# A change to a kernel

A Trainium2 kernel in raw Bass. Each change is traced through the code before it is run; then its result is given, and at the end why.

## The inputs

From the reference program:

~~~python
D_MODEL = 2048
BATCH = 1
SEQ = 256
DEPTH = 1
A_HEADS = 16
A_KV_HEADS = 4
A_HEAD_DIM = 64
A_GROUP = A_HEADS // A_KV_HEADS
WINDOW = 128
A_BLOCK = 128
A_Q_WIDTH = A_HEADS * A_HEAD_DIM
A_KV_WIDTH = A_KV_HEADS * A_HEAD_DIM
N_BUCKETS = 32
MAX_DISTANCE = 128
B_HEADS = 4
B_KEY_DIM = 128
B_VAL_DIM = 256
B_QK_WIDTH = B_HEADS * B_KEY_DIM
B_V_WIDTH = B_HEADS * B_VAL_DIM
B_GATE_RANK = 16
B_GATE_TAU = 16.0
B_CHUNK = 64
D_FF = -(-(8 * D_MODEL) // (3 * 256)) * 256
EPS = 1e-6
NEG_INF = -1e30
IN_SPLITS = (A_Q_WIDTH, A_KV_WIDTH, A_KV_WIDTH,
             B_QK_WIDTH, B_QK_WIDTH, B_V_WIDTH, B_GATE_RANK, B_V_WIDTH,
             D_MODEL, D_MODEL)
IN_WIDTH = sum(IN_SPLITS)
CHUNK = 64
Q_BLOCK = 128
CONV_WIDTH = 1024
CONV_K = 3
MLA_HEADS = 16
Q_LORA = 512
KV_LORA = 512
QK_NOPE = 128
QK_ROPE = 64
V_HEAD = 128
MLA_WIDTH = MLA_HEADS * V_HEAD
ROPE_THETA = 10000.0
MEM_TOKENS = 256
MEM_HEADS = 4
MEM_HEAD_DIM = 256
MEM_WIDTH = MEM_HEADS * MEM_HEAD_DIM
def setup_inputs(seed=0):
    out = dict(first_inputs(seed))
    for name, value in second_inputs(seed + 1).items():
        if name != "x":
            out[name + "_2"] = value
    return out
def setup_inputs(seed=0):
    import zlib
    import numpy as np
    out = dict(_drawn_inputs(seed))
    spreads = {}
    factors = {'norm_mix_g': 3.198,
     'sinks': 20.586,
     'b_gate': 3.283,
     'gla_norm_g': 7.158,
     'norm_ffn_g': 3.615,
     'norm_g_2': 4.453,
     'mla_q_norm_g_2': 39.067,
     'mla_kv_norm_g_2': 45.684,
     'mla_qn_nope_g_2': 40.134,
     'mla_qn_rope_g_2': 56.894,
     'mla_kn_nope_g_2': 42.416,
     'mla_kn_rope_g_2': 60.505,
     'mem_norm_g_2': 36.856,
     'mem_qn_g_2': 38.818,
     'mem_kn_g_2': 44.351}
    for name, (base, spread) in spreads.items():
        noise = np.random.default_rng([zlib.crc32(name.encode()), seed]).standard_normal(out[name].shape)
        drawn = base * np.exp(spread * noise) if base else spread * noise
        out[name] = __import__('jax').numpy.asarray(drawn.astype(out[name].dtype))
    for name, factor in factors.items():
        out[name] = (out[name] * factor).astype(out[name].dtype)
    return out
~~~

## The kernel

This version passes the check below. Parts that the changes do not touch are left out, as marked.

~~~python
from contextlib import ExitStack, contextmanager
import numpy as np
import concourse.bass as bass
from concourse import mybir
ALU = mybir.AluOpType
ACT = mybir.ActivationFunctionType
AX = mybir.AxisListType
F32 = mybir.dt.float32
F32R = mybir.dt.float32r
I32 = mybir.dt.int32
P = 128
S = 256
T = S // P
D = 2048
KT = D // P
CW = 512
# ... lines 17 to 59 left out
def shape_constants():
# ... lines 61 to 71 left out
    at, cols, o = {}, [], 0
    for name, a in parts.items():
# ... lines 74 to 76 left out
        cols.append(a)
    return at, np.ascontiguousarray(np.concatenate(cols, 1))
# ... lines 79 to 89 left out
class Count:
    def __init__(self):
        self.n, self.i, self.stride = 0, None, 0
    def at(self, k=0):
        v = self.n + k
        return v if self.i is None else v + self.i * self.stride
    def next(self, by=1):
        self.n += by
        return self.at()
    def rounds(self, size, k=0):
        v = (self.n + k) // size
        return v if self.i is None else v + self.i * (self.stride // size)
# ... lines 102 to 108 left out
        for c, by in counts.items():
            c.i, c.stride = i, by
        yield i
        for c, by in counts.items():
            assert c.n - starts[c] == by, (c.n - starts[c], by)
    for c, by in counts.items():
        c.i, c.stride, c.n = None, 0, starts[c] + n * by
def need(eng, sem, value):
    if isinstance(value, int) and value <= 0:
        return
    eng.wait_ge(sem, value)
# ... lines 120 to 126 left out
def segments():
# ... lines 128 to 132 left out
    out += [one("qa", "A", 0, KT, "w_in", C1["qa"]), one("qa", "A", 0, KT, "w_in", C1["qa"] + CW)]
    out += [one("kva", "A", 0, KT, "w_in", C1["ka"])]
    out += [one("qb", "A", 0, KT, "w_in", C1["qb"]), one("kb", "A", 0, KT, "w_in", C1["kb"])]
    out += [one("vb", "A", 0, KT, "w_in", C1["vb"] + k * CW) for k in range(2)]
    out += [one("ob", "A", 0, KT, "w_in", C1["ob"] + k * CW) for k in range(2)]
    out += [one("glow", "A", 0, KT, "w_in", C1["glow"], w=RANK, per=16)]
    for ks in ((0, 1, 2), (3,)):
        out += [one("gate_a", "A", 0, KT, "w_in", C1["ga"] + k * CW) for k in ks]
        out += [one("proj_a", "B", 0, 8, "w_proj_a", k * CW) for k in ks]
    out += [pairs("gate_b", "A", 0, KT, "w_in", C1["gb"]), *(one("proj_b", "B", 8, 8, "w_proj_b", k * CW) for k in range(4))]
    out += [one("w_out", "A", 0, KT, "w_out", k * CW) for k in range(4)]
    out += [("ffn_up", FF // CW, [Chunk("ffn_gate", "B", 0, KT, 2, CW, "w_ffn_gate", 0, CW),
                                  Chunk("ffn_up", "B", 0, KT, 2, CW, "w_ffn_up", 0, CW)])]
    out += [one("mem_k", "A", 0, KT, "w_mem_kv_2", k * CW) for k in range(2)]
    out += [one("mem_v", "A", 0, KT, "w_mem_kv_2", EH * ED + k * CW) for k in range(2)]
    out += [("ffn_down", 2, [Chunk("ffn_down", "B", 0, FT, 1, GRAN, "w_ffn_down", 0, GRAN)])]
    for h in range(2):
        out += [one("ez", "A", 0, KT, "w_in_2", C2["ez"] + h * CW), one("eq", "A", 0, KT, "w_in_2", C2["eq"] + h * CW)]
        out += [one("ge", "A", 0, KT, "w_in_2", C2["ge"] + k * CW) for k in (2 * h, 2 * h + 1)]
    out += [pairs("mem_out", "B", 8, 8, "w_mem_out_2", 0)]
    out += [one("cq", "A", 0, KT, "w_in_2", C2["cq"])]
    out += [one("kr", "A", 0, KT, "w_in_2", C2["kr"], w=DR, per=8)]
    out += [one("ckv", "A", 0, KT, "w_in_2", C2["ckv"])]
    for h in range(2):
        for n in ("cg", "u", "bg", "cz"):
            out += [one(n, "A", 0, KT, "w_in_2", C2[n] + h * CW)]
    mla = []
    for k in range(4):
        mla += [Chunk("uq", "B", 8, 4, 2, 384, "w_uq_2", k * 384, 4 * 384), Chunk("ukv", "B", 12, 4, 2, CW, "w_ukv_2", k * CW, 4 * CW)]
        j = k // 2
        if k % 2 == 0:
            mla += [Chunk("mz", "A", 0, KT, 2, CW, "w_in_2", C2["mz"] + j * CW, 2 * CW)]
        else:
            mla += [Chunk("gc", "A", 0, KT, 2, CW, "w_in_2", C2["gc"] + j * CW, 2 * CW),
                    Chunk("conv_out", "B", 0, 8, 2, CW, "w_conv_out_2", j * CW, 2 * CW)]
    out += [("mla", 2, mla)]
    out += [one("gm", "A", 0, KT, "w_in_2", C2["gm"] + k * CW) for k in range(4)]
    out += [one("mla_out", "B", 0, KT, "w_mla_out_2", k * CW) for k in range(4)]
    out += [one("w_o", "A", 0, KT, "w_o_2", k * CW) for k in range(4)]
    return out
FIRST = ("ob", "gate_a", "gate_b")
GATED = {"ob": "silu", "gate_a": "sigmoid", "ge": "sigmoid", "mz": "silu", "gc": "sigmoid", "gm": "sigmoid"}
TIMES = ("proj_a",)
SECOND = ("ez", "ge", "cz", "mz", "gc", "gm")
FG = FT // 4
GM_FIRST, GM_BACK = 3, (3, 3, 3, 3, 3, 2, 2, 2)
MLA_BACK = ((3, 2, 2, 1), (4, 3, 3, 2))
SWA_BACK = [(3, 2, 1)] * (AKV * T - 1) + [(3, 1, 2)]
def build(nc, ap, out, scratch):
    SEG = segments()
    ALL = [(c, k) for _, n, cs in SEG for k in range(n) for c in cs]
    with ExitStack() as ctx:
        def sb(name, shape, dt=F32):
            return ctx.enter_context(nc.sbuf_tensor(name, shape, dt))
        def sem(name):
            return ctx.enter_context(nc.semaphore(name))
        raw = sb("raw", [P, RAW, GRAN])
        w_hi = sb("w_hi", [P, SPL, GRAN], F32R)
        w_lo = sb("w_lo", [P, SPL, GRAN], F32R)
        w_hi32 = w_hi[:].bitcast(F32)
        XH = {n: sb(f"x_hi_{n}", [P, KT, S], F32R) for n in "AB"}
        XL = {n: sb(f"x_lo_{n}", [P, KT, S], F32R) for n in "AB"}
        xres = sb("xres", [P, T, D])
        stage = sb("stage", [P, 4, CW])
        work = sb("work", [P, 2048])
        etmp = sb("etmp", [P, T, CW])
        arena = sb("arena", [P, 54 * 256])
        cst = sb("cst", [P, CONST.shape[1]])
        gcol = sb("gcol", [P, NG])
        rope_g = sb("rope_g", [P, 2, DR])
        cs = sb("cs", [P, T, 2, 32])
        sinks = sb("sinks_sb", [P, AH])
# ... lines 205 to 249 left out
        silz = area(32, 16).rearrange("p (k t n) -> p k t n", k=4, t=T)
# ... lines 251 to 265 left out
        kr_two, fold = area(48, 1), arena[:, 49 * 256:49 * 256 + DR]
        fin_sq = area(4, 4)
        squared = area(16, 8).rearrange("p (k t n) -> p k t n", k=2, t=T)
        ezs = area(32, 4).rearrange("p (t n) -> p t n", t=T)
        eq_squares = area(0, 4).rearrange("p (t n) -> p t n", t=T)
        eqT = area(36, 2).rearrange("p (k s) -> p k s", k=2)
        grow_first, grow = arena[0:GAINS[0][1], 0:P], arena[0:NG - GAINS[0][1], P:2 * P]
        x_squared = area(24, 16).rearrange("p (k t n) -> p k t n", k=4, t=T)
        turns_at = area(52, 0.75).rearrange("p (k n) -> p k n", k=3)
        r_one, r_one_half = sm[:, 64:66], sm[:, 66:68]
        r_final, r_two_half = sm[:, 108:110], sm[:, 112:114]
        r_half, r_square = sm[:, 114:116], sm[:, 116:118]
        r_mem, r_mem_half = sm[:, 118:120], sm[:, 120:122]
        r_two, r_two_square, r_two_square_half = sm[:, 122:124], sm[:, 124:126], sm[:, 126:128]
        def cols(x, k):
            return x[:, k] if len(x.shape) == 4 else x[:, :, k * CW:(k + 1) * CW]
        acc = [ctx.enter_context(nc.psum_tensor(f"acc{i}", [P, T, 512], F32)) for i in range(2)]
        bankt = ctx.enter_context(nc.psum_tensor("banks", [P, 4, 512], F32))
        landed = [sem(f"landed{i}") for i in range(RAW)]
        hi_done, lo_done = sem("hi_done"), sem("lo_done")
        w_used = sem("w_used")
        acc_free = [sem("acc_free0"), sem("acc_free1")]
        unit_src, unit_done, unit_free = sem("unit_src"), sem("unit_done"), sem("unit_free")
        act_req, act_done = sem("act_req"), sem("act_done")
        step = sem("step")
        astep = sem("astep")
        x_in = [sem(f"x_in{k}") for k in range(4)]
        c_in, g_in, small_in = sem("c_in"), sem("g_in"), sem("small_in")
        ident_in, first_gain_in = sem("ident_in"), sem("first_gain_in")
        b_in, b_row, b_ready = sem("b_in"), sem("b_row"), sem("b_ready")
        gla_in, mem_in, fin_in = sem("gla_in"), sem("mem_in"), sem("fin_in")
        squares_done = sem("squares_done")
        x_split, ff_split, part_done = sem("x_split"), sem("ff_split"), sem("part_done")
        scored = sem("scored")
        stored = sem("stored")
        out_ready = sem("out_ready")
        block = ctx.enter_context(nc.Block())
        def weight_src(c, g, i):
            w = ap[c.weight]
            col = c.col if c.step == 0 else c.col + i * c.step
            v = w.rearrange("(k p) n -> p k n", p=P)[:, g * c.per:(g + 1) * c.per, :]
            return v[:, :, bass.ds(col, c.w)]
        @block.sync
        def _(sp):
            def x_quarter(k):
                sp.dma_start(cols(xres, k), cols(ap["x"].rearrange("(t p) n -> p t n", p=P), k)).then_inc(x_in[k], 16)
            def constants():
                sp.dma_start(cst[:, P:], ap["const"][:, P:]).then_inc(c_in, 16)
                o = 0
                for nm, rows in GAINS[1:]:
                    sp.dma_start(grow[o:o + rows, :], ap[nm].rearrange("(r p) -> r p", p=P)).then_inc(g_in, 16)
                    o += rows
                sp.dma_start(onehot, ap["onehot"]).then_inc(b_in, 16)
                sp.dma_start(rel_b, ap["rel_bias"]).then_inc(b_in, 16)
                sp.dma_start(bmask, ap["bias_mask"]).then_inc(b_in, 16)
                sp.dma_start(sinks[:], ap["sinks"].rearrange("(a n) -> a n", a=1).to_broadcast([P, AH])).then_inc(small_in, 16)
                sp.dma_start(rope_g[:, 0, :], ap["mla_qn_rope_g_2"].rearrange("(a n) -> a n", a=1).to_broadcast([P, DR])).then_inc(small_in, 16)
# ... lines 323 to 329 stand in the diff
                    need(sp, lo_done, G.at(1 - RAW))
                    s = G.slot(RAW)
# ... lines 332 to 337 stand in the diff
                        constants()
                def body(i):
                    for c in chunks:
                        for g in range(c.grans):
                            granule(c.per * c.w, weight_src(c, g, i), c.per)
                if n <= 2:
                    for i in range(n):
                        body(i)
                else:
                    with engine_loop(sp, n, {G: sum(c.grans for c in chunks)}) as i:
                        body(i)
                if name == "kva":
                    sp.wait_ge(b_ready, 16)
                    for q in range(0, P, BCOPY):
                        shifted = bass.AP(scratch.tensor, P - 1 - q, [[BIASW, BCOPY], [P * (BIASW + 1), AH], [1, 2 * P]])
                        sp.dma_start(bias_t[q:q + BCOPY], shifted).then_inc(b_ready, 16)
            for k in range(3):
                sp.wait_ge(out_ready, k + 1)
                sp.dma_start(out.rearrange("(t p) n -> p t n", p=P)[:, :, k * CW:(k + 1) * CW],
                             xres[:, :, k * CW:(k + 1) * CW]).then_inc(stored, 16)
            for t in range(T):
                sp.wait_ge(out_ready, 4 + t)
                sp.dma_start(out[t * P:(t + 1) * P, 3 * CW:], xres[:, t, 3 * CW:]).then_inc(stored, 16)
            sp.wait_ge(stored, 16 * 5)
        @block.tensor
        def _(pe):
            G, C, U, XS = Count(), Count(), Count(), Count()
            mm = pe.matmul
            def granule(c, g, bank, first_k=0, last_k=None):
                pe.wait_ge(lo_done, G.at(1))
                s = G.slot(SPL)
# ... lines 369 to 381 left out
                G.n += 1
            def stacked(c):
                w = c.w
                o = acc[C.slot(2)][:, 0, 0:S]
                for g in range(c.grans):
                    pe.wait_ge(lo_done, G.at(1))
                    both = w_hi[:, G.slot(SPL), 0:2 * c.per * w].rearrange("p (k n) -> p k n", k=c.per)
                    for k in range(c.per):
                        kt = g * c.per + k
                        mm(o[0:2 * w], both[:, k, :], XH["A"][:, kt, :], start=(kt == 0), stop=False, skip_group_check=True)
                        last = mm(o[0:w], both[:, k, 0:w], XL["A"][:, kt, :], start=False, stop=(kt == KT - 1), skip_group_check=True)
                    last.then_inc(w_used, 1)
                    G.n += 1
# ... lines 395 to 417 left out
            def back(k):
                for c, g in behind[0:k]:
                    if g == 0:
                        need(pe, acc_free[C.slot(2)], C.rounds(2))
                        if c.name in late:
                            late.remove(c.name)
                            activations()
                    if c.stacked:
                        stacked(c)
                    else:
                        granule(c, g, C.slot(2))
                    if g == c.grans - 1:
                        C.next()
                del behind[0:k]
# ... lines 432 to 434 left out
            def unit(fill, taken=False):
                pe.wait_ge(unit_src, U.at(1))
                if taken:
                    pe.wait_ge(unit_free, U.at())
                need(pe, unit_free, U.at(-3))
                u = U.slot(4)
                last = fill(bankt[:, u, :], stage[:, u, :])
                last.then_inc(unit_done, 1)
                U.n += 1
# ... lines 444 to 456 left out
            def turn_from(v, c0):
                def fill(b, s):
                    for k in range(2):
                        for t in range(T):
                            last = tr(b[:, (2 * k + t) * P:(2 * k + t + 1) * P], v[:, t, c0 + k * P:c0 + (k + 1) * P])
                    return last
                return fill
            def turn_quarter(v):
                unit(turn_from(v, 0))
                unit(turn_from(v, 256))
            def with_turn(c, v, waits=()):
                need(pe, acc_free[C.slot(2)], C.rounds(2))
                for g in range(c.grans):
                    if g in waits:
                        activations()
                    if g == 2:
                        turn_quarter(v)
                    granule(c, g, C.slot(2))
                C.n += 1
            def product_and_turn(name, total, into):
                one(name)
                for k in range(3):
                    with_turn(next_one(name), cols(total, k))
                with_turn(next_one(into), cols(total, 3), (0, 2, 4, 6))
            def turn_x(k):
                pe.wait_ge(x_in[k], 16)
                turn_quarter(cols(xres, k))
# ... lines 484 to 490 stand in the diff
            for g in range(c.grans):
                activations()
                granule(c, g, C.slot(2))
                if g in (0, 2, 4):
                    turn_x(g // 2 + 1)
            C.n += 1
            pe.wait_ge(c_in, 16)
            pe.wait_ge(g_in, 16 * (len(GAINS) - 1))
            unit(lambda b, s: tr(b[:, 0:NG - GAINS[0][1]], grow))
            pe.wait_ge(b_in, 16 * 3)
            unit(lambda b, s: mm(b[0:AH, 0:BIASW], rel_b, onehot, start=True, stop=True))
            for name in ("qa", "kva"):
                one(name)
                for _ in range(4):
                    unit(lambda b, s: turn_four(b, s, 2))
            background("qb", "kb", "vb", "vb", "ob", "ob", "glow")
            back(2)
            for _ in range(2):
                unit(turn_four)
            back(1)
            for g in range(AKV):
                for b in range(T):
                    nk = (b + 1) * P
# ... lines 514 to 600 left out
            for k in range(3):
                with_turn(next_one("w_out"), cols(xres, k))
            with_turn(chunks[0], cols(xres, 3), (0, 2, 4, 6))
            chunk(chunks[1])
            def ffn_pair(mem=None):
# ... lines 606 to 608 left out
                if mem is None:
                    chunk(chunks[1])
                else:
                    with_turn(chunks[1], cols(memx, mem))
# ... lines 613 to 631 left out
            def down_step(o, k, s, quarters, first, last):
                for t in range(T):
                    xh, xl = XH["B"][:, k, t * P:(t + 1) * P], XL["B"][:, k, t * P:(t + 1) * P]
# ... lines 635 to 640 left out
            def down_pass(o, part):
                for j in range(FG):
                    FS.n += 1
                    pe.wait_ge(ff_split, FS.n)
                    if part and j in (2, 3):
                        turn_quarter(cols(xres, j - 2))
                    b = 4 * ((part * FG + j) % 2)
                    end = j == FG - 1
                    for k in range(2 if part and end else 4):
                        pe.wait_ge(lo_done, G.at(1))
                        down_step(o, b + k, G.slot(SPL), (0, 1), j == 0 and k == 0, end and k == 3).then_inc(w_used, 1)
                        G.n += 1
                if part:
                    pe.wait_ge(lo_done, G.at(2))
                    down_step(o, b + 2, G.slot(SPL), (0,), False, False)
                    down_step(o, b + 3, G.slot(SPL, 1), (0,), False, True).then_inc(part_done, 1)
                    for k in (2, 3):
                        down_step(o, b + k, G.slot(SPL), (1,), False, k == 3).then_inc(w_used, 1)
                        G.n += 1
# ... lines 660 to 665 left out
            def first_mem_gate(c):
                need(pe, acc_free[C.slot(2)], C.rounds(2))
                for g in range(c.grans):
                    if g in (0, 2, 4, 6):
                        activations()
                    if g in (2, 3):
                        turn_quarter(cols(xres, g))
# ... lines 673 to 723 left out
            def with_pair(name, at, more=None, v=None):
                c = find(name)
                need(pe, acc_free[C.slot(2)], C.rounds(2))
                for g in range(c.grans):
                    if g == at:
                        if v is None:
                            unit(turn_pair)
                            unit(turn_pair)
                        else:
                            turn_quarter(v)
# ... lines 734 to 752 left out
            for h in range(2):
# ... lines 754 to 756 left out
                turn_quarter(cgt)
# ... lines 758 to 760 left out
            def mla_pair(ks, uq, ukv, *others, turn=False):
                chunk(uq)
                chunk(ukv)
                if turn:
                    turn_quarter(side2)
# ... lines 766 to 783 left out
                for h, t, o in both:
                    rows = slice(h * DR, (h + 1) * DR)
                    last = mm(o, qrT[rows, t * P:(t + 1) * P], krT[rows, 0:(t + 1) * P], start=False, stop=(t == T - 1),
                              skip_group_check=True)
                    if t == T - 1:
                        last.then_inc(unit_done, 1)
                U.n += 2
                back(ks[2])
                for h in range(2):
                    def fill(bk, s, h=h):
                        for k in range(3):
                            last = tr(bk[:, k * P:(k + 1) * P], work[:, h * 384 + k * P:h * 384 + (k + 1) * P])
                        return last
                    unit(fill)
                back(ks[3])
                def fill(bk, s):
                    for h in range(2):
                        for t in range(T):
                            o = bk[:, t * 256 + h * DV:t * 256 + (h + 1) * DV]
                            for k in range(t + 1):
                                last = mm(o, work[:, 1024 + h * 384 + (t + k) * P:1024 + h * 384 + (t + k + 1) * P],
                                          kvv[:, k, h * DV:(h + 1) * DV], start=(k == 0), stop=(k == t))
                    return last
                unit(fill, taken=True)
            for k in range(4):
                o = 7 * (k % 2)
                mla_pair(MLA_BACK[0], *chunks[o:o + 3])
                mla_pair(MLA_BACK[1], *chunks[o + 3:o + 7], turn=(k == 0))
            background("gm", "gm", "gm")
            back(GM_FIRST)
            for p in range(KT // 2):
                unit(turn_from(cols(silz, p // 2), (p % 2) * 256))
                back(GM_BACK[p])
            one("gm")
            activations()
            product_and_turn("mla_out", merged2, "w_o")
            for _ in range(2):
                one("w_o")
            c = next_one("w_o")
            first = c.grans - 2
            need(pe, acc_free[C.slot(2)], C.rounds(2))
            for g in range(first):
                granule(c, g, C.slot(2))
            pe.wait_ge(lo_done, G.at(2))
            for t in range(T):
                for g in range(2):
                    hi, lo = (w[:, G.slot(SPL, g), :].rearrange("p (k n) -> p k n", k=c.per) for w in (w_hi, w_lo))
                    for k in range(c.per):
                        kt = (first + g) * c.per + k
                        xh, xl = XH[c.x][:, kt, t * P:(t + 1) * P], XL[c.x][:, kt, t * P:(t + 1) * P]
                        o = acc[C.slot(2)][:, t, :]
                        mm(o, xh, hi[:, k, :], start=False, stop=False)
                        mm(o, xh, lo[:, k, :], start=False, stop=False)
                        last = mm(o, xl, hi[:, k, :], start=False, stop=(kt == KT - 1))
                last.then_inc(part_done, 1)
        class Walk:
            def __init__(self, eng):
                self.eng = eng
                self.G, self.E, self.C, self.U, self.R = Count(), Count(), Count(), Count(), Count()
# ... lines 843 to 874 left out
            def back(self, k):
                n = min(SPL - self.lead, self.most)
                if len(self.finished) > 1 or (self.finished and self.behind and self.behind[0].grans < SPL):
                    while self.finished:
                        self.take(self.finished.pop(0))
                self.ahead(n)
                while self.finished:
                    self.take(self.finished.pop(0))
                self.most -= n
                self.lead += n - k
                assert self.lead >= 0
                for _ in range(k):
                    self.left -= 1
                    if self.left == 0:
                        self.finished.append(self.behind.pop(0))
                        self.left = self.behind[0].grans if self.behind else 0
# ... lines 891 to 902 left out
        def _(act):
# ... lines 904 to 909 left out
            def split(c):
                s, r, n = W.G.slot(SPL), W.G.slot(RAW), c.per * c.w
                act.wait_ge(landed[r], (W.G.rounds(RAW) + 1) * 16)
                need(act, w_used, W.G.at(1 - SPL))
# ... lines 914 to 919 left out
                W.G.n += 1
            W.split = split
            def split_unit(dst, kt, gain=None):
                act.wait_ge(unit_done, W.U.at(1))
                b = W.bank()
                act.wait_ge(act_req, W.R.at(1))
                if gain is None:
                    ins = act.activation(XH[dst][:, kt:kt + 2, :].rearrange("p k s -> p (k s)"), b, ACT.Copy)
                else:
                    for k in range(2):
                        ins = act.activation(XH[dst][:, kt + k, :], b[:, k * S:(k + 1) * S], ACT.Copy,
                                             scale=gcol[:, gain + k:gain + k + 1])
                ins.then_inc(act_done, 1)
                W.R.next()
                W.U.n += 1
            def norm_split(dst, kt0, kts, gain):
                for p in range(kts // 2):
                    split_unit(dst, kt0 + 2 * p, gain + 2 * p)
            def product_and_turn(dst, gain=None):
                for k in range(4):
                    plain()
                    W.some(1)
                    for p in range(2):
                        split_unit(dst, 4 * k + 2 * p, None if gain is None else gain + 4 * k + 2 * p)
# ... lines 944 to 948 left out
            def half_tanh(dst, c):
                a = acc[W.C.slot(2)]
                half = r_half if c.name == "ffn_gate" else r_two_half if c.name in SECOND else r_one_half
                assert half is not r_one_half or c.name in FIRST
# ... lines 953 to 968 left out
            def gated(*into):
                for dst in into or (None,):
                    W.split_next()
                    if dst is None:
# ... lines 973 to 980 left out
                    w, o = width(h)
                    act.activation(x[:, o:o + w], x[:, o:o + w], ACT.Exp, bias=sm[:, 16 + h:17 + h],
                                          accum_out=sm[:, 24 + h:25 + h]).then_inc(act_done, 1)
                    W.R.next()
            def take(c):
                if GATED.get(c.name) == "silu":
                    evac_tanh(c)
                elif c.name in GATED:
                    evac_gate(places.pop(0), c)
                done_chunk(c)
            W.take = take
            places = [cols(merged1, k) for k in range(3)]
            skip_units(1)
            W.next, W.part = 1, 0
            W.ahead(1)
            for k, ahead in enumerate((2, 2, 2, 1)):
                for kt in (4 * k, 4 * k + 2):
                    split_unit("A", kt, GCOL["norm_mix_g"] + kt)
                W.ahead(ahead)
            def x_squares(ks):
                for k in ks:
                    for t in range(T):
# ... lines 1003 to 1008 stand in the diff
            skip_units(1)
            act.wait_ge(b_row, 1)
            copies = bass.AP(scratch.tensor, 0, [[P * (BIASW + 1), AH], [BIASW + 1, BCOPY], [1, BIASW]])
            act.dma_start(copies, bias_row.unsqueeze(1).to_broadcast([AH, BCOPY, BIASW])).then_inc(b_ready, 16)
            skip_units(1)
            plain()
            skip_units(4)
            plain()
            skip_units(4)
            W.background(7)
            W.back(2)
            skip_units(2)
            W.back(1)
            for g in range(AKV):
                for b in range(T):
                    W.back(SWA_BACK[g * T + b][0])
                    skip_units(2)
                    nk = (b + 1) * P
                    softmax(4, lambda h, nk=nk: (nk, h * nk))
                    act.wait_ge(act_req, W.R.at(1))
                    act.activation(sm[:, 32:36], sm[:, 28:32], ACT.Exp).then_inc(act_done, 1)
                    W.R.next()
# ... lines 1031 to 1042 left out
                    act.activation(XH["B"][:, 2 * g:2 * g + 2, b * P:(b + 1) * P],
# ... lines 1044 to 1076 left out
            for h in range(BH):
# ... lines 1078 to 1085 left out
                split_unit("B", 8 + 2 * h)
            W.back_end()
            gated(cols(merged1, 3))
            plain()
            gated(*(cols(side1, k) for k in range(4)))
            product_and_turn("A")
            act.dma_start(memx, ap["mem_2"].rearrange("(t p) n -> p t n", p=P)).then_inc(mem_in, 16)
            product_and_turn("B", GCOL["norm_ffn_g"])
            def ffn_pass(units=2, mem=None):
# ... lines 1095 to 1097 left out
                if mem is not None:
                    for kt in (4 * mem, 4 * mem + 2):
                        split_unit("A", kt, GCOL["mem_norm_g_2"] + kt)
# ... lines 1101 to 1116 left out
            def hidden_split(j):
# ... lines 1118 to 1121 left out
                for k in range(4):
                    ins = act.activation(XH["B"][:, b + k, :], ffT[:, o + k, :], ACT.Copy)
# ... lines 1124 to 1133 left out
            for j in range(FG + 1, 2 * FG):
                hidden_split(j)
                W.ahead(4)
                if j in (FG + 2, FG + 3):
                    for kt in (4 * (j - FG - 2), 4 * (j - FG - 2) + 2):
                        split_unit("A", kt, GCOL["norm_final_g"] + kt)
# ... lines 1140 to 1143 left out
            for k in (2, 3):
                for kt in (4 * k, 4 * k + 2):
                    split_unit("A", kt, GCOL["norm_final_g"] + kt)
                for t in range(T):
                    ins = act.activation(squared[:, k - 2, t, :], xres[:, t, k * CW:(k + 1) * CW], ACT.Square,
# ... lines 1149 to 1151 left out
            places += [cols(merged2, k) for k in range(4)]
            for h2 in range(2):
# ... lines 1154 to 1160 left out
                for hh in range(2):
# ... lines 1162 to 1170 left out
                    for t in range(T):
                        o = slice(t * 256, (t + 1) * 256)
# ... lines 1173 to 1180 left out
                    split_unit("B", 8 + 4 * h2 + 2 * hh)
                W.back_end()
            plain(4)
            def conv_split(h):
                for p in range(2):
                    act.wait_ge(act_req, W.R.at(1))
                    kt = 4 * h + 2 * p
                    act.activation(XH["B"][:, kt:kt + 2, :].rearrange("p k s -> p (k s)"), cvT[h][:, p * 512:(p + 1) * 512],
# ... lines 1189 to 1194 left out
            for p in range(2):
                split_unit("B", 8 + 2 * p, GCOL["mla_q_norm_g_2"] + 2 * p)
            plain()
            W.more()
            for p in range(2):
                split_unit("B", 12 + 2 * p, GCOL["mla_kv_norm_g_2"] + 2 * p)
# ... lines 1201 to 1244 left out
                W.back(ks[1])
                for dst, n, g in ((qnT, 512, "mla_qn_nope_g_2"), (knT, 512, "mla_kn_nope_g_2")):
                    evac_unit(dst.rearrange("p h s -> p (h s)"), n, gcol[:, GCOL[g]:GCOL[g] + 1])
                evac_unit(qrT, S)
                W.back(ks[2])
                skip_units(2)
                for h in range(2):
                    act.wait_ge(scored, SC.next())
                    for t in range(T):
                        k, o = 2 * h + t, h * 384 + t * P
                        ins = act.activation(work[:, o:o + (t + 1) * P], work[:, o:o + (t + 1) * P], ACT.Exp,
                                             bias=sm[:, 16 + k:17 + k], accum_out=sm[:, 24 + k:25 + k])
                    ins.then_inc(unit_src, 1 + h)
                W.back(ks[3])
                for h in range(2):
                    evac_unit(work[:, 1024 + h * 384:1024 + (h + 1) * 384], 384)
                W.ahead(4)
                W.back_end()
                skip_units(1)
            for i in range(2):
                for pr in range(4):
                    mla_pair(i, pr)
            W.background(3)
            places += [cols(side3, k) for k in range(3)]
            W.back(GM_FIRST)
            for p in range(KT // 2):
                W.back(GM_BACK[p])
                split_unit("B", 2 * p)
            W.back_end()
            gated(cols(side3, 3))
            product_and_turn("A")
            plain(4)
        @block.vector
        def _(dve):
            W = Walk(dve)
            V = Count()
            XS = Count()
            SRC, REQ, SQ = Count(), Count(), Count()
            def split(c):
                s, r, n = W.G.slot(SPL), W.G.slot(RAW), c.per * c.w
                dve.wait_ge(hi_done, W.G.at(1))
                if c.stacked:
                    both = "p (k d n) -> p k d n"
                    ins = dve.tensor_tensor(w_hi[:, s, 0:2 * n].rearrange(both, d=2, n=c.w)[:, :, 1, :],
                                            raw[:, r, 0:n].rearrange("p (k n) -> p k n", n=c.w),
                                            w_hi32[:, s, 0:2 * n].rearrange(both, d=2, n=c.w)[:, :, 0, :], ALU.subtract)
                else:
                    ins = dve.tensor_tensor(w_lo[:, s, 0:n], raw[:, r, 0:n], w_hi32[:, s, 0:n], ALU.subtract)
                ins.then_inc(lo_done, 1)
                W.G.n += 1
            W.split = split
            def tell(sem_):
                dve.sem_inc(sem_, 1)
# ... lines 1298 to 1342 left out
            def turn_and_split(dst, kt0, kts, gain, fill, back=()):
                n, lag = kts // 2, 2
                for p in range(n + lag):
# ... lines 1346 to 1351 left out
                    if p >= lag:
                        low_part(dst, kt0 + 2 * (p - lag), None if gain is None else gain + 2 * (p - lag), asked=not back)
# ... lines 1354 to 1356 left out
            def low_part(dst, kt, gain=None, asked=False):
                if not asked:
                    ask_high()
                dve.wait_ge(unit_done, W.U.at(1))
                b = W.bank()
                dve.wait_ge(act_done, W.R.next())
                hi, lo = XH[dst], XL[dst]
                if gain is None:
                    TT(lo[:, kt:kt + 2, :].rearrange("p k s -> p (k s)"), b,
                            hi[:, kt:kt + 2, :].rearrange("p k s -> p (k s)").bitcast(F32), ALU.subtract).then_inc(unit_free, 1)
                    dve.wait_ge(unit_free, W.U.next())
                else:
                    for k in range(2):
                        ins = STT(lo[:, kt + k, :], b[:, k * S:(k + 1) * S], gcol[:, gain + k:gain + k + 1],
                                  hi[:, kt + k, :].bitcast(F32), ALU.mult, ALU.subtract)
                    ins.then_inc(unit_free, 1)
                    dve.wait_ge(unit_free, W.U.next())
# ... lines 1374 to 1383 left out
            def turned_quarter(dst, k, gain=None, meanwhile=None):
# ... lines 1385 to 1391 left out
                for p in range(2):
                    kt = 4 * k + 2 * p
                    low_part(dst, kt, None if gain is None else gain + kt, asked=True)
                activations()
            def product_and_turn(dst, total, side):
                for k in range(4):
                    take_add_times(cols(total, k), cols(side, k))
# ... lines 1399 to 1427 left out
            def take_silu(dst, c=None):
                if c is None:
# ... lines 1430 to 1492 left out
            dve.sem_inc(unit_src, 1 + KT // 2)
            SRC.n += 1 + KT // 2
# ... lines 1495 to 1498 left out
            dve.sem_inc(act_req, KT // 2)
            REQ.n += KT // 2
            W.next, W.part = 1, 0
            W.ahead(1)
            for k, ahead in enumerate((2, 2, 2, 1)):
                for kt in (4 * k, 4 * k + 2):
                    low_part("A", kt, GCOL["norm_mix_g"] + kt, asked=True)
# ... lines 1506 to 1509 left out
            def other_gains():
# ... lines 1511 to 1513 left out
                two = gcol[:, GCOL["norm_final_g"]:GCOL["norm_final_g"] + KT]
                TT(two, two, gcol[:, GCOL["norm_g_2"]:GCOL["norm_g_2"] + KT], ALU.mult).then_inc(step, 1)
# ... lines 1516 to 1583 left out
            for g in range(AKV):
                for b in range(T):
# ... lines 1586 to 1631 left out
                    if (g, b) == (AKV - 1, T - 1):
# ... lines 1633 to 1635 left out
                        places += [cols(merged1, k) for k in range(3)]
# ... lines 1637 to 1642 left out
                    half = [x["B"][:, 2 * g:2 * g + 2, b * P:(b + 1) * P] for x in (XL, XH)]
# ... lines 1644 to 1711 left out
            for h in range(BH):
# ... lines 1713 to 1750 left out
                low_part("B", 8 + 2 * h, asked=(h == BH - 1))
# ... lines 1752 to 1754 left out
            take_times(cols(merged1, 3))
# ... lines 1756 to 1758 left out
            for k in range(4):
                take_add(cols(xres, k))
                turned_quarter("B", k, GCOL["norm_ffn_g"], meanwhile=lambda: row_part(xres, k))
# ... lines 1762 to 1773 left out
            def ffn_pass(i, first=False, mem=None):
                if mem is not None:
# ... lines 1776 to 1780 left out
                if mem is not None:
# ... lines 1782 to 1793 left out
                if mem is not None:
                    for kt in (4 * mem, 4 * mem + 2):
                        low_part("A", kt, GCOL["mem_norm_g_2"] + kt, asked=True)
# ... lines 1797 to 1800 left out
                if mem is not None:
# ... lines 1802 to 1880 left out
            take_scaled(cols(memv, 0), r_mem_half)
            def hidden_split(j, meanwhile=None):
                if j >= 2:
                    dve.wait_ge(w_used, W.G.at(-4))
                ask_high()
                if meanwhile is not None:
# ... lines 1887 to 1889 left out
                for k in range(4):
                    ins = TT(XL["B"][:, b + k, :], ffT[:, o + k, :], XH["B"][:, b + k, :].bitcast(F32), ALU.subtract)
# ... lines 1892 to 1894 left out
            def square_parts(k):
                g = fin_g[:, k * CW:(k + 1) * CW]
                for t in range(T):
                    v = xres[:, t, k * CW:(k + 1) * CW]
# ... lines 1899 to 1904 left out
            take_scaled(cols(memv, 1), r_mem_half)
# ... lines 1906 to 1911 left out
            for t in range(T):
                x = xres[:, t, 0:2 * CW].rearrange("p (q n) -> p q n", q=2)
# ... lines 1914 to 1919 left out
            for j in range(FG + 1, 2 * FG):
# ... lines 1921 to 1924 left out
                if j in (FG + 2, FG + 3):
                    for kt in (4 * (j - FG - 2), 4 * (j - FG - 2) + 2):
                        low_part("A", kt, GCOL["norm_final_g"] + kt)
# ... lines 1928 to 1931 left out
            def add_part(k):
                a = acc[W.C.slot(2)]
                W.C.next()
                TT(cols(xres, k), a[:], cols(xres, k), ALU.add).then_inc(acc_free[W.C.slot(2, -1)], 1)
# ... lines 1936 to 1946 left out
            for k in (2, 3):
                for kt in (4 * k, 4 * k + 2):
                    low_part("A", kt, GCOL["norm_final_g"] + kt, asked=True)
# ... lines 1950 to 1982 left out
            for h2 in range(2):
# ... lines 1984 to 2012 left out
                for hh in range(2):
# ... lines 2014 to 2053 left out
                    low_part("B", 8 + 4 * h2 + 2 * hh)
                W.back_end()
            activations()
            for k in range(4):
                take_times(cols(merged2, k))
                for t in range(T):
                    v = xres[:, t, k * CW:(k + 1) * CW]
# ... lines 2061 to 2063 left out
            def conv_split(h):
                for p in range(2):
# ... lines 2066 to 2071 left out
                    TT(XL["B"][:, kt:kt + 2, :].rearrange("p k s -> p (k s)"), y,
                       XH["B"][:, kt:kt + 2, :].rearrange("p k s -> p (k s)").bitcast(F32), ALU.subtract).then_inc(unit_free, 1)
# ... lines 2074 to 2164 left out
            for p in range(2):
                low_part("B", 8 + 2 * p, GCOL["mla_q_norm_g_2"] + 2 * p)
# ... lines 2167 to 2190 left out
            for p in range(2):
                low_part("B", 12 + 2 * p, GCOL["mla_kv_norm_g_2"] + 2 * p)
# ... lines 2193 to 2203 left out
            def mla_pair(i, pr, uq, ukv, *others):
# ... lines 2205 to 2223 left out
                gate, total = cols(silz, j), cols(merged2, j)
# ... lines 2225 to 2250 left out
                dve.reciprocal(sm[:, 24:28], sm[:, 24:28]).then_inc(step, 1)
                dve.wait_ge(step, V.next())
                four = sm[:, 24:28].rearrange("p (h t) -> p h t", h=2)
                TT(four, four, r_two.unsqueeze(1).to_broadcast([P, 2, T]), ALU.mult).then_inc(step, 1)
                dve.wait_ge(step, V.next())
                W.U.next(2)
                W.ahead(4)
                W.back_end()
                dve.wait_ge(unit_done, W.U.at(1))
                b = W.bank()
                for t in range(T):
                    for h in range(2):
                        o = (pr % 2) * 256 + h * DV
                        z = silz[:, j, t, o:o + DV]
                        ins = STT(z, b[:, t * 256 + h * DV:t * 256 + (h + 1) * DV], sm[:, 24 + 2 * h + t:25 + 2 * h + t], z, ALU.mult, ALU.mult)
                ins.then_inc(unit_free, 1)
                dve.wait_ge(unit_free, W.U.next())
            for i in range(2):
                for k in range(2):
                    mla_pair(i, 2 * k, *mla_cc[7 * k:7 * k + 3])
                    mla_pair(i, 2 * k + 1, *mla_cc[7 * k + 3:7 * k + 7])
            W.background(3)
            for p in range(KT // 2):
                dve.sem_inc(unit_src, 1)
                SRC.n += 1
            W.back(GM_FIRST)
            for p in range(KT // 2):
                W.back(GM_BACK[p])
                low_part("B", 2 * p)
            activations()
            W.back_end()
            take_sigmoid()
            product_and_turn("A", merged2, side3)
            for k in range(3):
                take_add(cols(xres, k))
                tell(out_ready)
            W.split_next()
            a = acc[W.C.slot(2)]
            for t in range(T):
                dve.wait_ge(part_done, 2 + t)
                v = xres[:, t, 3 * CW:]
                STT(v, a[:, t, :], 0.5, v, ALU.mult, ALU.add).then_inc(out_ready, 1)
_FLAT = ("norm_mix_g", "sinks", "b_gate", "gla_norm_g", "norm_ffn_g", "norm_final_g", "norm_g_2", "conv_w_2",
         "mla_q_norm_g_2", "mla_kv_norm_g_2", "mla_qn_nope_g_2", "mla_qn_rope_g_2", "mla_kn_nope_g_2", "mla_kn_rope_g_2",
         "mem_norm_g_2", "mem_qn_g_2", "mem_kn_g_2", "positions_2")
def kernel(**inputs):
    import concourse.bacc as _bacc
    from concourse.bass_utils import run_bass_kernel_spmd as _run
    nc = _bacc.Bacc("TRN2", target_bir_lowering=False, num_devices=1, dynamic_dma_scratch_size=1024)
    arrays, ap = {}, {}
    given = {n: np.ascontiguousarray(a) for n, a in inputs.items()}
    for n, a in given.items():
        given[n] = a.reshape(-1) if n in _FLAT else a if a.ndim == 2 and n == "rel_bias" else a.reshape(a.shape[-2:])
    given.update(const=CONST, onehot=ONEHOT, bias_mask=BIAS_MASK)
    for n, a in given.items():
# ... lines 2306 to 2312 left out
~~~

## The check

Each version is built for the chip and then run in the instruction-level simulator with its race detector on. The run must end, and the outputs must be finite and agree with the reference within bounds. A version can fail by a data race, a semaphore race, a deadlock, NaN or inf, wrong values, a read of memory that it has not written, or a refusal by the build. The simulator fills memory that was never written with NaN and refuses most reads of bytes that still belong to an earlier tile.

## Change 1, to the kernel above

~~~diff
--- before.py
+++ after.py
@@ -323,7 +323,10 @@
                 sp.dma_start(rope_g[:, 1, :], ap["mla_kn_rope_g_2"].rearrange("(a n) -> a n", a=1).to_broadcast([P, DR])).then_inc(small_in, 16)
                 for t in range(T):
                     sp.dma_start(posi[:, t:t + 1], ap["positions_2"].rearrange("(t p a) -> t p a", p=P, a=1)[t]).then_inc(small_in, 16)
-            x_quarter(0)
+            def x_eighth(k):
+                o = slice(k * CW // 2, (k + 1) * CW // 2)
+                sp.dma_start(xres[:, :, o], ap["x"].rearrange("(t p) n -> p t n", p=P)[:, :, o]).then_inc(x_in[0], 16)
+            x_eighth(0)
             G = Count()
             for name, n, chunks in SEG:
                 def granule(dst_size, src, shape):
@@ -332,6 +335,8 @@
                     dst = raw[:, s, 0:dst_size].rearrange("p (k n) -> p k n", k=shape)
                     sp.dma_start(dst, src).then_inc(landed[s], 16)
                     G.n += 1
+                    if G.i is None and G.n == 1:
+                        x_eighth(1)
                     if G.i is None and G.n in (2, 4, 6):
                         x_quarter(G.n // 2)
                     if G.i is None and G.n == RAW:
@@ -484,7 +489,9 @@
             pe.wait_ge(ident_in, 16)
             pe.wait_ge(first_gain_in, 16)
             unit(lambda b, s: tr(b[:, 0:GAINS[0][1]], grow_first))
-            turn_x(0)
+            for p in range(2):
+                pe.wait_ge(x_in[0], 16 * (p + 1))
+                unit(turn_from(cols(xres, 0), p * 256))
             c = next_one("qa")
             for _ in range(16):
                 tr(acc[1][:, 0, 0:P], ident)
@@ -1003,6 +1010,7 @@
                         ins = act.activation(x_squared[:, k, t, :], xres[:, t, k * CW:(k + 1) * CW], ACT.Square,
                                              accum_out=sm[:, 4 + 4 * t + k:5 + 4 * t + k])
                 return ins
+            act.wait_ge(x_in[0], 16 * 2)
             x_squares((0, 1))
             plain()
             x_squares((2, 3)).then_inc(squares_done, 1)
~~~

### Trace

1. The diff, hunk by hunk.
   - Sync, first hunk: `x_quarter(0)` becomes `x_eighth(0)`, which writes `xres[:, :, 0:256]` and adds 16 to `x_in[0]`.
   - Sync, second hunk: after the first weight granule, `x_eighth(1)` writes `xres[:, :, 256:512]` and adds 16 to the same `x_in[0]`.
   - Tensor: `turn_x(0)` becomes two units, p = 0 and 1, waiting for `x_in[0]` at 16 and at 32.
   - Scalar: a wait for `x_in[0] >= 32` is added before `x_squares((0, 1))`.

2. Slices and shapes. For k = 0, `k * CW // 2` to `(k + 1) * CW // 2` is 0:256. For k = 1 it is 256:512. Together they equal the old quarter. Source and destination are both [128, 2, 256] fp32, and the last dim is contiguous. The outer dim is 128 partitions on each side, so each DMA is spread over 16 engines. No space is added.

3. Is `x_eighth(1)` issued exactly once? The condition is `G.i is None and G.n == 1`, tested just after `G.n += 1`. The first segment is `one("qa", ...)`, outside an engine loop. G.n goes 0 to 1, then 2, 3 and so on, and never returns to 1 while `G.i` is None, since `engine_loop` leaves the count at starts + n * by. It is issued once, so `x_in[0]` ends at 32. Quarters 1 to 3 are still issued at G.n = 2, 4 and 6 on their own semaphores.

4. Does the tensor engine produce the same units? The old `turn_x(0)` called `turn_quarter`, which is `unit(turn_from(v, 0))` and `unit(turn_from(v, 256))`. The new loop calls `turn_from(cols(xres, 0), p * 256)` with p = 0 and 1. It has the same two units, bank slots and U counts. Each fill makes four 128-wide transposes, 512 fp32 columns, one bank. Units, `unit_src` and `unit_done` therefore match the scalar and vector walks. This closes.

5. Can the wait at 16 be met before the first eighth has landed?
   - The queue order on sync is `x_eighth(0)` (+16 on `x_in[0]`), granule 0 (+16 on `landed[s]`), `x_eighth(1)` (+16 on `x_in[0]`).
   - Between them stands only `need(sp, lo_done, G.at(1 - RAW))`. At G.n = 0 its value is 1 - RAW, which is not positive for any RAW of at least 1, so `need` returns without a wait. Nothing makes sync wait on the first eighth's completion, so both DMAs can be in flight on one semaphore.
   - The Trainium skill's DMA page states that a DMA's 16 increments come one by one from engines that finish independently, that completion is not FIFO per issuing engine, and that two DMAs in flight sharing a semaphore can satisfy an intermediate wait too soon.
   - One example: twelve engines finish the first eighth and four of those already finish the second. The semaphore reads 16 while four engines' partitions of columns 0:256 have not landed.
   - `pe.wait_ge(x_in[0], 16)` with p = 0 then releases the transposes of `xres[:, t, 0:256]`.

   The value 16 does not identify which DMA met it. This is a fault.

6. Does an earlier wait on the tensor engine cover it? Before the loop stand `ident_in` and `first_gain_in`, semaphores of other transfers. Neither says that `x_eighth(0)` has landed. `unit_src` in the first `unit` comes from `dve.sem_inc(unit_src, 1 + KT // 2)`, a bulk grant whose printed line is tied to no x transfer. No printed line closes step 5.

7. The wait at 32 for p = 1: total increments are exactly 32, so reaching it needs both DMAs complete. That wait is sound. The first one alone is ambiguous.

8. The scalar wait at `16 * 2` is also the full total. It precedes reads of `xres[:, t, 0:1024]`. Could it deadlock? Sync issues both eighths without waiting on ACT, so no cycle forms. Quarter 1 is ordered by `x_in[1]` through the units that the scalar engine consumed earlier in `split_unit`. This closes.

9. Compare other shared semaphores. `g_in` is waited at `16 * (len(GAINS) - 1)`, `b_in` at `16 * 3` and `stored` at `16 * 5`, each the full total. `b_ready` is waited at 16 on sync before further increments are issued. The four x quarters had one semaphore each. Those patterns avoid an intermediate wait beside a second transfer in flight, which the new code introduces.

10. Weighing. Slices, counts and units all match, and no hang or build refusal appears. The fault is the intermediate wait of 16 on `x_in[0]` with two unordered DMAs adding to it. Its consequence could be an unordered read of `xres`, but the wait itself is met first and is ambiguous on every schedule in structure. The forecast is a semaphore race. The remaining doubt is whether the detector treats two DMAs of one queue as ordered.

Verdict before the run: it fails with a semaphore race (chance of passing: 8 in 100).

### Result

The version failed with a semaphore race.

~~~text
SemaphoreRace: PE (I-1583) waits for semaphore $120 x_in0 >= 16, which can be met by SP (I-52) (incremented it to 16) and also by SP (I-54) (incremented it to 32): on hardware the wait may pass after either.
~~~

## Trying a fix

Step 5 found this fault: PE's wait for x_in0 >= 16 can be met by I-52, the DMA of x_eighth(0), or by I-54, that of x_eighth(1), which brings the total to 32. Each eighth needs its own semaphore, with its readers waiting there for 16.

~~~diff
--- before.py
+++ after.py
@@ -290,5 +290,5 @@
         step = sem("step")
         astep = sem("astep")
-        x_in = [sem(f"x_in{k}") for k in range(4)]
+        x_in = [sem(f"x_in{k}") for k in range(5)]
         c_in, g_in, small_in = sem("c_in"), sem("g_in"), sem("small_in")
         ident_in, first_gain_in = sem("ident_in"), sem("first_gain_in")
@@ -326,5 +326,5 @@
             def x_eighth(k):
                 o = slice(k * CW // 2, (k + 1) * CW // 2)
-                sp.dma_start(xres[:, :, o], ap["x"].rearrange("(t p) n -> p t n", p=P)[:, :, o]).then_inc(x_in[0], 16)
+                sp.dma_start(xres[:, :, o], ap["x"].rearrange("(t p) n -> p t n", p=P)[:, :, o]).then_inc(x_in[4 * k], 16)
             x_eighth(0)
             G = Count()
@@ -491,5 +491,5 @@
             unit(lambda b, s: tr(b[:, 0:GAINS[0][1]], grow_first))
             for p in range(2):
-                pe.wait_ge(x_in[0], 16 * (p + 1))
+                pe.wait_ge(x_in[4 * p], 16)
                 unit(turn_from(cols(xres, 0), p * 256))
             c = next_one("qa")
@@ -1011,5 +1011,5 @@
                                              accum_out=sm[:, 4 + 4 * t + k:5 + 4 * t + k])
                 return ins
-            act.wait_ge(x_in[0], 16 * 2)
+            act.wait_ge(x_in[4], 16)
             x_squares((0, 1))
             plain()
~~~

x_in[0] and x_in[4] each receive one DMA's 16, so a wait for 16 names its eighth. The tensor engine waits for both before their transposes; ACT has consumed the resulting units before x_squares, which orders its reads too. Indices 1 to 3 keep their quarters. One semaphore is added, which fits unless left-out code takes many. A left-out reader of x_in[0] is the remaining doubt, and a small one. Chance of passing: 92 in 100.

The patched version passed the check.

The run confirms that the two eighths no longer meet on one count; the patched version was not run on a chip. The patch cures the fault and keeps the split and the early first unit, at the price of one more semaphore. `x_in[4]` breaks the rule that index k names quarter k. ACT's wait for the first eighth now comes through `unit_done`. The ACT hunk is needed, since `x_in[0]` now ends at 16 and the old wait for 32 would never be met. The kernel before the change passed with no wait of ACT's own there, beside the units it had consumed; with the two eighths no run tested that.

## Why change 1 failed

The deciding rule is that an increment which a wait does not count must be ordered after that wait, or after the increments that the wait counts. The increment of `x_eighth(1)` was ordered after neither, so the message names both DMAs as able to meet the wait for 16. The Trainium skill's DMA page gives the hardware ground, increments from engines that finish independently. A chip could be harmed: by that page the PE may transpose stale `xres` data (not run). Before the change a single DMA incremented `x_in[0]`, so 16 was its full total.

The trace in hindsight. The forecast was right, and step 5 decided it. Step 3 rests partly on left-out lines of `segments()` for "qa" being first, and step 6 on left-out lines ahead of the PE and vector code it describes. The message settles step 6 and the doubt in step 10 as far as this wait goes: no earlier wait ordered the pair, and the detector does not take the increments of these two DMAs on `x_in[0]` as ordered, though one queue issues both. The full-total wait at 32 drew no message before this one; the failing run does not clear it further, and the patched version no longer has it.

To carry over. When one DMA is split in two so that a consumer can start on the first part, check that no wait takes an intermediate count of a semaphore both parts increment while both can be in flight. Each part needs its own semaphore, or the consumer a wait for the full total, or the second part must be issued only after the first has landed or after the wait has passed.
